# A change to a kernel

A Trainium2 kernel in raw Bass. Each change is traced through the code before it is run; then its result is given, and at the end why.

## The inputs

From the reference program:

~~~python
D_MODEL = 1024
BATCH = 1
SEQ = 512
DEPTH = 2
N_MIXERS = 2
N_MLA_LAYERS = (DEPTH + 1) // 2
N_SWA_LAYERS = DEPTH // 2
N_DENSE_LAYERS = (DEPTH + 1) // 2
N_MOE_LAYERS = DEPTH // 2
MLA_HEADS = 8
MLA_Q_RANK = 256
MLA_KV_RANK = 256
MLA_NOPE_DIM = 128
MLA_ROPE_DIM = 64
MLA_V_DIM = 128
MLA_QK_DIM = MLA_NOPE_DIM + MLA_ROPE_DIM
MLA_DOWN_DIM = MLA_Q_RANK + MLA_KV_RANK + MLA_ROPE_DIM
ROPE_THETA = 10000.0
SWA_Q_HEADS = 16
SWA_KV_HEADS = 4
SWA_GROUP = SWA_Q_HEADS // SWA_KV_HEADS
SWA_HEAD_DIM = 64
SWA_WINDOW = 128
SWA_Q_DIM = SWA_Q_HEADS * SWA_HEAD_DIM
SWA_KV_DIM = SWA_KV_HEADS * SWA_HEAD_DIM
SWA_QKV_DIM = SWA_Q_DIM + 2 * SWA_KV_DIM
BLOCK = 128
FFN_DIM = 2816
N_EXPERTS = 8
TOP_K = 2
EXPERT_DIM = 2048
EPS = 1e-6
NEG_INF = -1e30
kernel_name = "hybrid_mla_swa_moe_encoder"
_drawn_inputs = setup_inputs
def setup_inputs(seed: int = 0) -> dict:
    key = jax.random.key(seed)
    ks = iter(jax.random.split(key, 32))
    def nrm(shape, fan_in):
        return jax.random.normal(next(ks), shape, jnp.float32) * (fan_in ** -0.5)
    def gain(shape):
        return 1.0 + 0.02 * jax.random.normal(next(ks), shape, jnp.float32)
    NA, NS, ND, NM = N_MLA_LAYERS, N_SWA_LAYERS, N_DENSE_LAYERS, N_MOE_LAYERS
    D = D_MODEL
    return {
        "x": jax.random.normal(next(ks), (BATCH, SEQ, D), jnp.float32),
        "mla_norm": gain((NA, D)),
        "mla_w_dqkv": nrm((NA, D, MLA_DOWN_DIM), D),
        "mla_q_norm": gain((NA, MLA_Q_RANK)),
        "mla_w_uq": nrm((NA, MLA_Q_RANK, MLA_HEADS, MLA_QK_DIM), MLA_Q_RANK),
        "mla_kv_norm": gain((NA, MLA_KV_RANK)),
        "mla_w_uk": nrm((NA, MLA_KV_RANK, MLA_HEADS, MLA_NOPE_DIM), MLA_KV_RANK),
        "mla_w_uv": nrm((NA, MLA_KV_RANK, MLA_HEADS, MLA_V_DIM), MLA_KV_RANK),
        "mla_w_o": nrm((NA, MLA_HEADS * MLA_V_DIM, D), MLA_HEADS * MLA_V_DIM),
        "swa_norm": gain((NS, D)),
        "swa_w_qkv": nrm((NS, D, SWA_QKV_DIM), D),
        "swa_sink": 0.5 * jax.random.normal(next(ks), (NS, SWA_Q_HEADS), jnp.float32),
        "swa_w_o": nrm((NS, SWA_Q_DIM, D), SWA_Q_DIM),
        "ffn_norm": gain((ND, D)),
        "ffn_w_gate": nrm((ND, D, FFN_DIM), D),
        "ffn_w_up": nrm((ND, D, FFN_DIM), D),
        "ffn_w_down": nrm((ND, FFN_DIM, D), FFN_DIM),
        "moe_norm": gain((NM, D)),
        "moe_router": nrm((NM, D, N_EXPERTS), D),
        "moe_w_gate": nrm((NM, N_EXPERTS, D, EXPERT_DIM), D),
        "moe_w_up": nrm((NM, N_EXPERTS, D, EXPERT_DIM), D),
        "moe_w_down": nrm((NM, N_EXPERTS, EXPERT_DIM, D), EXPERT_DIM),
        "final_norm": gain((D,)),
    }
def setup_inputs(seed=0):
    import zlib
    import numpy as np
    out = dict(_drawn_inputs(seed))
    spreads = {}
    factors = {'mla_norm': 4.83,
     'mla_q_norm': 5.288,
     'mla_kv_norm': 5.035,
     'final_norm': 8.0,
     'swa_norm': 8.0,
     'swa_sink': 8.0,
     'ffn_norm': 8.0,
     'moe_norm': 6.196}
    for name, (base, spread) in spreads.items():
        noise = np.random.default_rng([zlib.crc32(name.encode()), seed]).standard_normal(out[name].shape)
        drawn = base * np.exp(spread * noise) if base else spread * noise
        out[name] = __import__('jax').numpy.asarray(drawn.astype(out[name].dtype))
    for name, factor in factors.items():
        out[name] = (out[name] * factor).astype(out[name].dtype)
    return out
~~~

## The kernel

This version passes the check below. Parts that the changes do not touch are left out, as marked.

~~~python
from contextlib import ExitStack
import numpy as np
import concourse.bass as bass
from concourse import mybir
F32 = mybir.dt.float32
F32R = mybir.dt.float32r
I32 = mybir.dt.int32
ALU = mybir.AluOpType
ACT = mybir.ActivationFunctionType
AXX = mybir.AxisListType.X
P = 128
S = 512
D = 1024
NT = S // P
KD = D // P
EPS = 1e-6
QR = 256
KVR = 256
NOPE = 128
ROPE = 64
HEADS = 8
QK = NOPE + ROPE
DOWN = QR + KVR + ROPE
MLA_SCALE = QK ** -0.5
KVH = 4
GRP = 4
HD = 64
QH = KVH * GRP
SCALE8 = 8.0
SWA_SCALE = HD ** -0.5
WIN = 128
SPAN = 3 * P
FFN = 2816
NE = 8
ED = 2048
FB = 256
FEW = 32
FFN_STEPS = FFN // FB
MOE_STEPS = ED // FB
FFN_TOTAL = 2 * FFN_STEPS
CAP = S
BASE = 16640
def build_trunk(nc, a, out):
    hn_d = nc.dram_tensor("hn_rows", [S, D], F32, kind="Internal").ap()
    y_d = nc.dram_tensor("expert_rows", [2 * S, D], F32, kind="Internal").ap()
    def at(name, shape, offset, dt=F32):
        return nc.alloc_sbuf_tensor_at(name, shape, dt, offset=offset)
    class Region:
        def __init__(self, start, end):
            self.at, self.end = start, end
        def __call__(self, name, shape, dt=F32):
            size = int(np.prod(shape[1:])) * 4
            x = at(name, shape, self.at, dt)
            self.at += (size + 31) // 32 * 32
            assert self.at <= self.end, (name, self.at, self.end)
            return x
    fixed = Region(BASE, 229344)
    H = fixed("H", [P, NT, D])
    GB = [fixed("gain_a", [P, D]), fixed("gain_b", [P, D])]
    XG = [fixed("rows_a", [P, D]), fixed("rows_b", [P, D])]
    IDN = fixed("identity", [P, P])
    TRI = fixed("earlier", [P, P])
    ONES = fixed("ones", [P, P])
    small = lambda n, w, dt=F32: fixed(n, [P, w], dt)
    SS, SD, RS = small("mean_square", NT), small("std", NT), small("rstd", NT)
    EPSC = small("eps", 1)
    CNT = small("counts", NE + 1, I32)
    LST = small("slot_tokens", NE * NT, I32)
    LSM = small("slot_rows", NE * NT, I32)
    LSG = small("slot_gather", NE * NT, I32)
    G12 = small("gates", 2 * NT)
    AREA = fixed.at
# ... lines 73 to 76 left out
    m_wo = at("mla_wo", [P, HEADS, D], AREA)
# ... lines 78 to 92 left out
    m_oT = r("mla_oT", [P, HEADS, S])
# ... lines 94 to 110 left out
    RAW = r.at
    ROUTED = AREA + 4 * KD * S + 2048
# ... lines 113 to 123 left out
    GAP = 8192
    s_xT = at("swa_xT_hi", [P, KD, S], AREA, F32R)
    s_xl = at("swa_xT_lo", [P, KD, S], RAW + 4 * GAP, F32R)
    PARTS = (RAW, RAW + 6 * GAP, RAW + 10 * GAP)
    assert 4 * KD * 512 == 2 * GAP
    s_w = [at(f"w_qkv{i}", [P, KD, 512], o) for i, o in enumerate(PARTS)]
    s_wl = [at(f"w_qkv_lo{i}", [P, KD, 512], o, F32R) for i, o in enumerate(PARTS)]
    s_wh = [at(f"w_qkv_hi{i}", [P, KD, 512], RAW + o * GAP, F32R) for i, o in enumerate((12, 8, 2))]
    s_wo = [at(f"swa_wo{c}", [P, GRP, D], PARTS[c]) for c in range(2)]
    r = Region(ROUTED, RAW)
    s_s = [r(f"swa_scores{i}", [P, GRP, SPAN]) for i in range(2)]
    s_o = at("swa_oT", [P, 2, GRP, S], RAW + 4 * GAP)
    r = Region(RAW + 8 * GAP, PARTS[2])
    s_p = [r(f"swa_probs{i}", [P, GRP, SPAN]) for i in range(2)]
    r = Region(RAW + 12 * GAP, RAW + 14 * GAP)
    s_pT = [r(f"swa_probsT{i}", [P, 3, GRP, P]) for i in range(2)]
    r = Region(RAW + 14 * GAP, 229344)
    s_q = r("swa_qT", [P, 2, GRP, S])
    s_k = r("swa_kT", [P, 2, S])
    s_v = r("swa_v", [P, NT, KVH * HD])
    s_dist = r("distance", [P, SPAN])
    s_snk, s_sk8 = r("sink", [P, QH]), r("sink8", [P, QH])
    s_mx, s_nm = r("swa_max", [P, 16 * GRP]), r("swa_neg", [P, 16 * GRP])
    s_es, s_sm = r("swa_esink", [P, 16 * GRP]), r("swa_sum", [P, 16 * GRP])
    s_rc = r("swa_rcp", [P, 16 * GRP])
    r = Region(AREA, RAW)
    g_xT = r("moe_xT", [P, KD, S])
    g_rt = r("router", [P, KD, NE])
    g_c = r("route_consts", [P, 2, NT, NE])
    rt = lambda n, k=NE: r(n, [P, NT, k])
    g_sc = r("slot_consts", [P, P + NE * NT + 2 * NT])
    assert r.at <= ROUTED
    g_lg, g_eq, g_w1, g_l2, g_w2 = (rt(n) for n in ("lg", "eq", "w1", "l2", "w2"))
    g_oh = r("choices", [P, 2, NT, NE])
    g_o1, g_o2 = g_oh[:, 0, :, :], g_oh[:, 1, :, :]
    g_m = r("chosen", [P, (NT + 1) * NE])
# ... lines 160 to 170 left out
    y_out = [r(f"out{i}", [P, D]) for i in range(2)]
    ctx = ExitStack()
    with ctx:
        PS = ctx.enter_context(nc.psum_tensor("PS", [P, 8, 512], F32))
        sem = lambda n: ctx.enter_context(nc.semaphore(n))
        ld_h = [sem(f"ld_h{t}") for t in range(NT)]
        ld_id, ld_gain, ld_wd, ld_tab, ld_uq, ld_uk, ld_uv, ld_mwo = (
            sem(n) for n in ("ld_id", "ld_gain", "ld_wd", "ld_tab", "ld_uq", "ld_uk", "ld_uv", "ld_mwo"))
        ld_sw = [sem(f"ld_sw{c}") for c in range(3)]
        ld_sc, ld_swo, ld_route = (sem(n) for n in ("ld_sc", "ld_swo", "ld_route"))
        gain_b = sem("gain_b_loaded")
        chain = sem("dve_chain")
        ss_ready, std_ready, xn_ready, xT_tr, xT_ev = (
            sem(n) for n in ("ss_ready", "std_ready", "xn_ready", "xT_tr", "xT_ev"))
        eps_set, wkr_ready, wqr_ready = sem("eps_set"), sem("wkr_ready"), sem("wqr_ready")
        dq_done, sq_done, cstd, cn_ready, ct_tr, ct_ev, kr_done, kr_ready = (
            sem(n) for n in ("dq_done", "sq_done", "cstd", "cn_ready", "ct_tr", "ct_ev", "kr_done", "kr_ready"))
        pj_lo, qs_ready, qh_ready, ks_ready, kh_ready = (
            sem(n) for n in ("pj_lo", "qs_ready", "qh_ready", "ks_ready", "kh_ready"))
# ... lines 190 to 200 left out
        q_done, q_ev, sv_done, sv_ev, ss_done, st_ready, sm_ready, se_done, sp_ready, st_tr, spt_ev, spv_done, so_ev = (
            sem(n) for n in ("q_done", "q_ev", "sv_done", "sv_ev", "ss_done", "st_ready", "sm_ready", "se_done",
                             "sp_ready", "st_tr", "spt_ev", "spv_done", "so_ev"))
# ... lines 204 to 215 left out
        WIDE = (0, 1, 2, 3)
        X_BANKS = ((4, 5), (6, 7))
        QK_CHUNKS = (8, 9, 0, 1, 2, 3, 4, 5, 6, 7)
        U_MOE, S_MOE = 2, FFN_TOTAL
        ONE, TWO, FEWER = (1, False), (2, False), (1, True)
        def shares(kind, k):
            nt, few = kind
            return (k,) if nt == 1 and not few else (k // 2, k // 2)
        def steps(eng, s0, par0, n, step, more):
            assert more or n % 2
            step(s0, par0, 0, True)
            step(s0 + 1, 1 - par0, 1, True)
            with eng.Fori(0, (n - 2) // 2) as j:
                step(s0 + (j * 2 + 2), par0, 2, True)
                step(s0 + (j * 2 + 3), 1 - par0, 2, True)
            if n % 2:
                step(s0 + (n - 1), par0, 2, more)
        def by_count(eng, n, body):
            with eng.If(n > P + FEW):
                body(TWO)
            with eng.Else():
                with eng.If(n > P):
                    body(FEWER)
                with eng.Else():
                    body(ONE)
        @block.sync
        def _(sp):
            def gain(dst, src, s):
                sp.dma_start(dst, src.partition_broadcast(P)).then_inc(s, 16)
            xt = a["x"].rearrange("b (t p) d -> (b t) p d", p=P)
            wd = a["mla_w_dqkv"][0].rearrange("(k p) n -> p k n", p=P)
# ... lines 247 to 260 left out
            gain(GB[1][:, :], a["ffn_norm"][0], gain_b)
            sp.dma_start(TRI[:, :], a["earlier"]).then_inc(ld_route, 16)
            sp.dma_start(ONES[:, :], a["ones"]).then_inc(ld_route, 16)
            sp.wait_ge(dq_done, NT)
            sp.wait_ge(kr_done, 1)
            sp.wait_ge(wqr_ready, 6)
            sp.dma_start(m_wo[:, :, :], a["mla_w_o"][0].rearrange("(h p) n -> p h n", p=P)).then_inc(ld_mwo, 16)
            sp.wait_ge(xn_ready, NT)
            gain(GB[0][:, :], a["swa_norm"][0], ld_gain)
            def load_g(s, par, rows):
                for i in range(2):
                    sp.wait_ge(lo_g, s * 2 + (i + 1))
                    sp.dma_start(f_rg[par][i][:, :, :], rows(i)).then_inc(raw_g[par][i], 16)
            def load_d(s, par, down):
                sp.wait_ge(lo_d, s + 1)
                sp.dma_start(f_rd[par][:, :, :], down).then_inc(raw_d[par], 16)
            sp.wait_ge(pv_done, HEADS)
            def ffn_g(s):
                load_g(s, s % 2, lambda i: a["ffn_gu"][s % FFN_STEPS, i])
# ... lines 280 to 291 left out
                    sp.dma_start(s_w[c][:, k:k + 4, :], wq[:, k:k + 4, c * 512:(c + 1) * 512]).then_inc(ld_sw[c], 16)
            sp.wait_ge(out_free, 2)
            sp.dma_start(s_dist[:, :], a["distance"]).then_inc(ld_sc, 16)
            gain(s_snk[:, :], a["swa_sink"][0], ld_sc)
            wo = a["swa_w_o"].rearrange("(c r p) n -> p c r n", c=2, r=GRP)
            sp.wait_ge(xn_ready, 3 * NT)
            gain(GB[1][:, :], a["moe_norm"][0], gain_b)
            for c in range(2):
                sp.wait_ge(q_done, 4 * c + 6)
                sp.dma_start(s_wo[c][:, :, :], wo[:, c]).then_inc(ld_swo, 16)
            sp.wait_ge(q_done, 10)
            sp.dma_start(g_rt[:, :, :], a["moe_router"][0].rearrange("(k p) n -> p k n", p=P)).then_inc(ld_route, 16)
            sp.dma_start(g_c[:, :, :, :], a["route_consts"]).then_inc(ld_route, 16)
            sp.dma_start(g_sc[:, :], a["slot_consts"]).then_inc(ld_route, 16)
            for t in range(NT):
                sp.wait_ge(xn_ready, 3 * NT + t + 1)
                sp.dma_start(hn_d[t * P:(t + 1) * P, :], XG[t % 2][:, :]).then_inc(hn_st[t % 2], 16)
            sp.wait_ge(wo_add, 4 * NT)
            def expert_gu(e, f):
                return lambda i: a["moe_gu"][bass.ds(e, 1), f, i].rearrange("o p k f -> (o p) k f")
            def expert_down(e, f):
                return a["moe_down"][bass.ds(e, 1), f].rearrange("o p c n -> (o p) c n")
# ... lines 314 to 316 left out
                    def loads():
                        if few:
                            sp.wait_ge(gu_done, s * 2 + 6)
                        over = f + 2 >= MOE_STEPS
                        load_g(s + 2, f % 2, expert_gu(nxt if over else e, (f + 2) % MOE_STEPS))
                    def loads_down():
                        if few or f == 0:
                            sp.wait_ge(down_done, s + 2)
                        over = f + 1 == MOE_STEPS
                        load_d(s + 1, (f + 1) % 2, expert_down(nxt if over else e, (f + 1) % MOE_STEPS))
# ... lines 327 to 333 left out
            def second_loads(s):
                sp.wait_ge(gu_done, s * 2 + 4)
                load_g(s + 1, 1, lambda i: a["moe_gu"][0, 1, i])
                sp.wait_ge(down_done, s + 1)
                load_d(s, 0, a["moe_down"][0, 0])
            def experts(sfirst, turn):
                second_loads(sfirst)
                if turn == 0:
                    sp.wait_ge(cnt_ready, 1)
                with sp.Fori(0, NE) as e:
                    nxt = sp.snap((e + 1) % NE, min_val=0, max_val=NE - 1)
                    if turn:
                        expert_loads(e, nxt, sfirst, False)
                    else:
                        n = sp.value_load(CNT[0:1, bass.ds(e, 1)], min_val=0, max_val=CAP)
                        by_count(sp, n, lambda kind: expert_loads(e, nxt, sfirst, kind == FEWER))
# ... lines 350 to 369 left out
        def _(pe):
            pe.sem_inc(gu_done, 4)
            pe.sem_inc(down_done, 2)
            pe.wait_ge(ld_id, 16)
            def x_transpose(norm, phase, t, banks, emptied=None):
                pe.wait_ge(xn_ready, NT * norm + t + 1)
                for hf in range(2):
                    i = 2 * t + hf
                    if i >= len(banks):
                        if emptied is None:
                            pe.wait_ge(xT_ev, 2 * NT * phase + i - len(banks) + 1)
                        else:
                            pe.wait_ge(emptied, i - len(banks) + 1)
                    for k in range(4):
                        c = 4 * hf + k
                        last = pe.transpose(PS[:, banks[i % len(banks)], k * P:(k + 1) * P],
                                            XG[t % 2][:, c * P:(c + 1) * P], IDN[:, :])
                    last.then_inc(xT_tr, 1)
            def passes(dst, xh, xl, wh, wl, start, stop):
                pe.matmul(dst, xh, wh, start=start, stop=False)
                pe.matmul(dst, xh, wl, start=False, stop=False)
                return pe.matmul(dst, xl, wh, start=False, stop=stop)
# ... lines 392 to 464 left out
                if h + 1 < HEADS:
                    scores(h + 1)
                if h:
                    pe.wait_ge(o_ev, h)
                pe.wait_ge(pt_ev, NT * h + NT)
                for c in range(NT):
                    last = pe.matmul(PS[:, 7, :], m_v[:, c, h * P:(h + 1) * P], m_pT[b][:, c, :],
                                     start=c == 0, stop=c == NT - 1)
                last.then_inc(pv_done, 1)
            def out_projection(phase, oT, w, behind):
                for i in range(2 * NT):
                    t, n = i // 2, i % 2
                    if i >= 4:
                        pe.wait_ge(wo_add, 2 * NT * phase + i - 3)
                    for c in range(8):
                        last = pe.matmul(PS[:, i % 4, :], oT(c)[:, t * P:(t + 1) * P],
                                         w(c)[:, n * 512:(n + 1) * 512], start=c == 0, stop=c == 7)
                    last.then_inc(wo_done, 1)
                    if i % 2 and t:
                        behind(t - 1)
                behind(NT - 1)
            pe.wait_ge(o_ev, HEADS)
            pe.wait_ge(ld_mwo, 16)
            out_projection(0, lambda c: m_oT[:, c, :], lambda c: m_wo[:, c, :],
                           lambda t: None)
            def unit_x(t, banks=None):
                for hf in range(2):
                    for k in range(4):
                        c = 4 * hf + k
                        last = pe.transpose(PS[:, (banks or X_BANKS[t])[hf], k * P:(k + 1) * P],
                                            XG[t][:, c * P:(c + 1) * P], IDN[:, :])
                    last.then_inc(xu_tr[t], 1)
            def unit(u, s0, par0, n, kind, source, more, free, before_last, b_behind_a=False):
                nt, few = kind
# ... lines 499 to 507 left out
                def to_columns(s):
                    for t in range(nt):
                        pe.wait_ge(h_ready, s * 4 + (1 if few else (t + 1) * four[0]))
                        for c in range(2):
                            last = pe.transpose(PS[:, 6 + t, c * P:(c + 1) * P], f_h[t][:, c * P:(c + 1) * P],
                                                IDN[:, :])
                        last.then_inc(ht_tr, two[0])
                def few_to_columns(s):
                    pe.wait_ge(h_ready, s * 4 + 4)
                    for c in range(2):
                        last = pe.transpose(PS[:, 7, c * P:(c + 1) * P], f_h[1][:, c * P:(c + 1) * P], IDN[:, :])
                    last.then_inc(ht_tr, two[0])
# ... lines 520 to 573 left out
            def ffn_x():
                pe.wait_ge(xn_ready, NT + 3)
                unit_x(0)
# ... lines 577 to 579 left out
                def source(t, u=u):
                    pe.wait_ge(xn_ready, NT + 2 * u + t + 1)
                def free(u=u):
                    if u:
                        pe.wait_ge(out_free, u)
                unit(u, u * FFN_STEPS, u * FFN_STEPS % 2, FFN_STEPS, TWO, source, u == 0, free,
                     (lambda: x_transpose(2, 1, 0, (4, 5, 6, 7))) if u else ffn_x, u == 0)
            def swa_v(t):
                pe.wait_ge(sx_lo, 2 * t + 2)
                if t >= 2:
                    pe.wait_ge(sv_ev, t - 1)
                tok, col = slice(t * P, (t + 1) * P), slice(KVH * HD, 2 * KVH * HD)
                for k in range(KD):
                    last = passes(PS[:, 4 + t % 2, 0:KVH * HD], s_xT[:, k, tok], s_xl[:, k, tok],
                                  s_wh[2][:, k, col], s_wl[2][:, k, col], k == 0, k == KD - 1)
                last.then_inc(sv_done, 1)
# ... lines 596 to 626 left out
            def swa_keys(i):
                return [kt for kt in (i % NT - 1, i % NT, i % NT + 1) if 0 <= kt < NT]
            def swa_values(i):
                g = i // NT
                half, keys = g % 2, swa_keys(i)
                pe.wait_ge(spt_ev, i + 1)
                if i:
                    pe.wait_ge(so_ev, i)
                for j, kt in enumerate(keys):
                    last = pe.matmul(PS[half * HD:half * HD + HD, 7, :], s_v[:, kt, g * HD:(g + 1) * HD],
                                     s_pT[i % 2][:, j, :, :].rearrange("p r q -> p (r q)"),
                                     start=j == 0, stop=j == len(keys) - 1)
                last.then_inc(spv_done, 1)
# ... lines 640 to 649 left out
                for j in range(len(swa_keys(i))):
                    for r_ in range(GRP):
                        last = pe.transpose(PS[:, 4 + j, r_ * P:(r_ + 1) * P],
                                            s_p[i % 2][:, r_, j * P:(j + 1) * P], IDN[:, :])
                last.then_inc(st_tr, 1)
                if i:
                    swa_values(i - 1)
            swa_values(15)
            pe.wait_ge(so_ev, 16)
            pe.wait_ge(ld_swo, 32)
            def logits(t):
                pe.wait_ge(xT_ev, 4 * NT + 2 * t + 2)
                for k in range(KD):
                    last = pe.matmul(PS[:, 0, t * NE:(t + 1) * NE], g_xT[:, k, t * P:(t + 1) * P], g_rt[:, k, :],
                                     start=k == 0, stop=k == KD - 1)
                return last
            def moe_x(t):
                if t == NT - 1:
                    pe.wait_ge(ld_route, 80)
                    pe.wait_ge(wo_add, 2 * NT + 6)
                    for t2 in range(t):
                        logits(t2)
                x_transpose(3, 2, t, (6, 7))
            out_projection(1, lambda c: s_o[:, c // GRP, c % GRP, :], lambda c: s_wo[c // GRP][:, c % GRP, :],
                           moe_x)
            logits(NT - 1).then_inc(lg_done, 1)
            pe.wait_ge(m_ready, 1)
            pe.matmul(PS[:, 5, 0:(NT + 1) * NE], TRI[:, :], g_m[:, :], start=True, stop=False)
            for back in range(1, NT + 1):
                last = pe.matmul(PS[:, 5, back * NE:(NT + 1) * NE], ONES[:, :], g_m[:, 0:(NT + 1 - back) * NE],
                                 start=False, stop=back == NT)
            last.then_inc(rk_done, 1)
            for i in range(2 * NT):
                pe.wait_ge(hot_ready, i + 1)
# ... lines 684 to 687 left out
            def expert(e, turn, kind):
                def source(t):
                    pe.wait_ge(xg_ready[t], e * 16 + 16 * (NE * turn + 1))
                def free():
                    pe.wait_ge(yo_ready, e * 2 + (2 * NE * turn + 2))
                def next_x():
                    pe.wait_ge(xg_ready[0], e * 16 + 16 * (NE * turn + 2))
                    unit_x(0)
                unit(e + (U_MOE + NE * turn), e * MOE_STEPS + (S_MOE + turn * NE * MOE_STEPS), 0, MOE_STEPS, kind,
                     source, True, free, next_x)
# ... lines 698 to 707 left out
        def _(act):
            def copy(dst, src):
                return act.activation(dst, src, ACT.Copy)
            def std(norm, t):
                act.wait_ge(ss_ready, NT * norm + t + 1)
                act.activation(SD[:, t:t + 1], SS[:, t:t + 1], ACT.Sqrt, bias=EPSC[:, :]).then_inc(std_ready, 1)
            def x_evict(phase, xT, t, banks):
                for hf in range(2):
                    act.wait_ge(xT_tr, 2 * NT * phase + 2 * t + hf + 1)
                    copy(xT[:, 4 * hf:4 * hf + 4, t * P:(t + 1) * P],
                         PS[:, banks[(2 * t + hf) % len(banks)], :].rearrange("p (k q) -> p k q", k=4)).then_inc(xT_ev, 1)
            def stds_and_x(norm, phase, xT, banks):
                for t in range(NT):
                    std(norm, t)
                    if t:
                        x_evict(phase, xT, t - 1, banks)
                x_evict(phase, xT, NT - 1, banks)
            act.wait_ge(eps_set, 1)
            def c_std(t):
                act.wait_ge(dq_done, t + 1)
                for i in range(2):
                    act.activation(m_junk[:, i, :], PS[:, 4 + t % 2, i * QR:(i + 1) * QR], ACT.Square,
                                   accum_out=m_sq[:, 2 * t + i:2 * t + i + 1]).then_inc(sq_done, 1)
                act.wait_ge(sq_done, 2 * t + 2)
                act.activation(m_sd[:, 2 * t:2 * t + 2], m_sq[:, 2 * t:2 * t + 2], ACT.Sqrt, scale=1.0 / QR,
                               bias=EPSC[:, :]).then_inc(cstd, 1)
# ... lines 734 to 745 left out
            for half in range(2):
                copy(m_kr[half * ROPE:(half + 1) * ROPE, :], m_t1[:, :]).then_inc(kh_ready, 1)
            for i in range(2 * NT):
                act.wait_ge(v_done, i + 1)
                copy(m_v[:, i // 2, (i % 2) * 512:(i % 2 + 1) * 512], PS[:, i % 4, :]).then_inc(v_ev, 1)
            def project_evict(h):
                if h >= 2:
                    act.wait_ge(sc_done, NT * (h - 1))
                act.wait_ge(pj_done, 3 * h + 2)
                copy(m_qn[h % 2][:, :], PS[:, 4, :]).then_inc(pj_ev, 1)
                act.wait_ge(pj_done, 3 * h + 3)
                copy(m_kn[h % 2][:, :], PS[:, 5, :]).then_inc(pj_ev, 1)
                act.wait_ge(qs_ready, h + 1)
                copy(m_qr[h % 2][0:ROPE, :], m_t1[:, :]).then_inc(qh_ready, 1)
            def o_evict(h):
                act.wait_ge(pv_done, h + 1)
                copy(m_oT[:, h, :], PS[:, 7, :]).then_inc(o_ev, 1)
            project_evict(0)
            for h in range(HEADS):
# ... lines 765 to 783 left out
            def qkv_high(c):
                act.wait_ge(ld_sw[c], 32)
                for k in range(0, KD, 4):
                    copy(s_wh[c][:, k:k + 4, :], s_w[c][:, k:k + 4, :]).then_inc(sw_hi, 1)
            def hi_gu(s, par):
                for i in range(2):
                    act.wait_ge(raw_g[par][i], s * 8 + (16 - 8 * par))
                    act.wait_ge(gu_done, s * 2 + 2)
                    copy(f_hg[par][:, 4 * i:4 * i + 2, :], f_rg[par][i][:, 0:2, :])
                    copy(f_hg[par][:, 4 * i + 2:4 * i + 4, :], f_rg[par][i][:, 2:4, :]).then_inc(hi_g, 1)
            def unit_x_high(u, t, banks=None):
                for hf in range(2):
                    act.wait_ge(xu_tr[t], u * 2 + (hf + 1))
                    copy(f_xh[:, 4 * hf:4 * hf + 4, t * P:(t + 1) * P],
                         PS[:, (banks or X_BANKS[t])[hf], :].rearrange("p (k q) -> p k q", k=4))\
                        .then_inc(xhi_ev[t], 1)
            def unit(u, s0, par0, n, kind, more, before_last, behind_x=None):
                nt, few = kind
                two, four = shares(kind, 2), shares(kind, 4)
# ... lines 803 to 808 left out
                def hidden_T(s):
                    for t in range(nt):
                        act.wait_ge(ht_tr, s * 2 + (t + 1) * two[0])
                        copy(f_hh[:, t, :, :], PS[:, 6 + t, 0:2 * P].rearrange("p (c q) -> p c q", c=2))\
                            .then_inc(hth_done, 2 if few else two[0])
                def step(s, par, which, nxt):
# ... lines 815 to 825 left out
                    if few:
                        act.wait_ge(gu_done, s * 2 + 6)
                        copy(f_cb[0:FEW, :], PS[FEW:2 * FEW, 5, 0:FB])
                        copy(f_cb[2 * FEW:3 * FEW, :], PS[3 * FEW:P, 5, 0:FB]).then_inc(sg_done, 1)
                    act.wait_ge(raw_d[par], s * 8 + (16 - 8 * par))
                    act.wait_ge(down_done, s + 1)
                    copy(f_hd[par][:, 0, :], f_rd[par][:, 0, :])
                    if few:
                        act.wait_ge(h_ready, s * 4 + 2)
                        act.activation(f_sb, f_gb[:, 0:FB], ACT.Silu).then_inc(sg_done, 2)
                    copy(f_hd[par][:, 1, :], f_rd[par][:, 1, :]).then_inc(hi_d, 1)
                steps(act, s0, par0, n, step, more)
                hidden_T(s0 + (n - 1))
# ... lines 839 to 847 left out
            def swa_v_evict(t):
                act.wait_ge(sv_done, t + 1)
                copy(s_v[:, t, :], PS[:, 4 + t % 2, 0:KVH * HD]).then_inc(sv_ev, 1)
            x_evict(1, s_xT, 1, (4, 5, 6, 7))
            for t in range(2, NT):
# ... lines 853 to 860 left out
            for i, chunk in enumerate(QK_CHUNKS):
# ... lines 862 to 864 left out
                dst = s_q[:, chunk // GRP, chunk % GRP, :] if chunk < 8 else s_k[:, chunk - 8, :]
                copy(dst, PS[:, i % 4, :]).then_inc(q_ev, 1)
            def swa_probs(i):
                t = i % NT
                w = (min(NT, t + 2) - max(0, t - 1)) * P
                act.wait_ge(sm_ready, i + 1)
                if i >= 2:
                    act.wait_ge(st_tr, i - 1)
                for r_ in range(GRP):
                    act.activation(s_p[i % 2][:, r_, 0:w], s_s[i % 2][:, r_, 0:w], ACT.Exp, scale=SWA_SCALE,
                                   bias=s_nm[:, GRP * i + r_:GRP * i + r_ + 1],
                                   accum_out=s_sm[:, GRP * i + r_:GRP * i + r_ + 1])
                c = slice(GRP * i, GRP * i + GRP)
                act.activation(s_es[:, c], s_es[:, c], ACT.Exp, scale=SWA_SCALE).then_inc(se_done, 1)
            def swa_o_evict(i):
                t, half, c = i % NT, (i // NT) % 2, i // NT // 2
                act.wait_ge(spv_done, i + 1)
                rows = slice(half * HD, half * HD + HD)
                copy(s_o[rows, c, :, t * P:(t + 1) * P],
                     PS[rows, 7, :].rearrange("p (r q) -> p r q", r=GRP)).then_inc(so_ev, 1)
            swa_probs(0)
            swa_probs(1)
            for i in range(16):
                t = i % NT
                nk = min(NT, t + 2) - max(0, t - 1)
                act.wait_ge(st_tr, i + 1)
                if i >= 2:
                    act.wait_ge(spv_done, i - 1)
                for j in range(nk):
                    last = copy(s_pT[i % 2][:, j, :, :], PS[:, 4 + j, :].rearrange("p (r q) -> p r q", r=GRP))
                last.then_inc(spt_ev, 1)
                if i + 2 < 16:
                    swa_probs(i + 2)
                if i:
                    swa_o_evict(i - 1)
            swa_o_evict(15)
            stds_and_x(3, 2, g_xT, (6, 7))
            act.wait_ge(d_ready, 1)
            act.activation(g_e[:, :], g_d[:, :], ACT.Exp).then_inc(e_ready, 1)
            hi_gu(S_MOE, 0)
            act.wait_ge(cnt_ready, 1)
            def expert(e, turn, kind):
                u = e + (U_MOE + NE * turn)
                s0 = e * MOE_STEPS + (S_MOE + turn * NE * MOE_STEPS)
                unit(u, s0, 0, MOE_STEPS, kind, True, lambda: unit_x_high(u + 1, 0))
# ... lines 910 to 932 left out
        def _(dve):
# ... lines 934 to 936 left out
            def link(ins):
                count[0] += 1
                ins.then_inc(chain, 1)
                dve.wait_ge(chain, count[0])
            tt, ts, stt = dve.tensor_tensor, dve.tensor_scalar, dve.scalar_tensor_tensor
            def mean_square(t, squares=None):
                if squares is None:
                    squares = PS[:, 4:6, :].rearrange("p b n -> p (b n)")
                dve.tensor_tensor_reduce(out=squares, in0=H[:, t, :], in1=H[:, t, :],
                                         scale=1.0 / D, scalar=0.0, op0=ALU.mult, op1=ALU.add,
                                         accum_out=SS[:, t:t + 1]).then_inc(ss_ready, 1)
            def rstd(norm, t):
                dve.wait_ge(std_ready, NT * norm + t + 1)
                link(dve.reciprocal(RS[:, t:t + 1], SD[:, t:t + 1]))
            def rows(t, gain_, dst=None):
                return stt((dst or XG[t % 2])[:, :], H[:, t, :], RS[:, t:t + 1], gain_[:, :], ALU.mult, ALU.mult)
            def lo_part(dst, src, hi):
                return tt(dst, src, hi.bitcast(F32), ALU.subtract)
            dve.memset(EPSC[:, :], EPS).then_inc(eps_set, 1)
            for t in range(NT):
# ... lines 957 to 963 left out
                if t >= 2:
                    dve.wait_ge(xT_tr, 2 * (t - 1))
                rows(t, GB[0]).then_inc(xn_ready, 1)
            dve.wait_ge(ld_tab, 48)
            for t in range(NT):
# ... lines 969 to 975 left out
            def rope():
                tt(m_t1[:, :], PS[0:ROPE, 6, :], m_tab[0:ROPE, :], ALU.mult)
                link(tt(m_t2[:, :], PS[ROPE:P, 6, :], m_tab[ROPE:P, :], ALU.mult))
                return tt(m_t1[:, :], m_t1[:, :], m_t2[:, :], ALU.add)
# ... lines 980 to 983 left out
            def rope_head(h):
# ... lines 985 to 992 left out
                for i, (hi, lo) in enumerate(((m_qn, m_qnl), (m_kn, m_knl))):
                    dve.wait_ge(pj_ev, 2 * h + i + 1)
                    lo_part(lo[h % 2][:, :], PS[:, 4 + i, :], hi[h % 2][:, :]).then_inc(pj_lo, 1)
                dve.wait_ge(qh_ready, h + 1)
                lo_part(m_qr[h % 2][ROPE:P, :], m_t1[:, :], m_qr[h % 2][0:ROPE, :]).then_inc(qr_ready, 1)
            def normalise(h, qt):
                i = NT * h + qt
                dve.wait_ge(ex_done, i + 1)
                link(dve.reciprocal(m_rc[:, i:i + 1], m_sm[:, i:i + 1]))
                ts(m_p[h % 2][:, qt, :], m_p[h % 2][:, qt, :], m_rc[:, i:i + 1], None, ALU.mult).then_inc(pn_ready, 1)
            rope_head(0)
            for h in range(HEADS):
                for qt in range(NT):
                    i = NT * h + qt
                    dve.wait_ge(sc_done, i + 1)
                    link(dve.reduce_max(m_mx[:, i:i + 1], PS[:, qt, :], AXX))
                    ts(m_nm[:, i:i + 1], m_mx[:, i:i + 1], -MLA_SCALE, None, ALU.mult).then_inc(nm_ready, 1)
                    if qt:
                        normalise(h, qt - 1)
                normalise(h, NT - 1)
                if h + 1 < HEADS:
                    rope_head(h + 1)
            def add_projection(phase, norm, then):
                for t in range(NT):
                    for n_ in range(2):
                        i, c = 2 * t + n_, slice(n_ * 512, (n_ + 1) * 512)
                        dve.wait_ge(wo_done, 2 * NT * phase + i + 1)
                        tt(H[:, t, c], H[:, t, c], PS[:, i % 4, :], ALU.add).then_inc(wo_add, 1)
                    dve.wait_ge(wo_add, 2 * NT * phase + 2 * t + 2)
                    if t:
                        dve.wait_ge(ss_ready, NT * norm + t)
                    mean_square(t)
                    rstd(norm, t)
                    then(t)
            def qkv_low(c, order):
                for k in range(0, KD, 4):
                    dve.wait_ge(sw_hi, 2 * order + k // 4 + 1)
                    lo_part(s_wl[c][:, k:k + 4, :], s_w[c][:, k:k + 4, :], s_wh[c][:, k:k + 4, :]).then_inc(sw_lo, 1)
            def swa_x_low(t, banks):
                for hf in range(2):
                    dve.wait_ge(xT_ev, 2 * NT + 2 * t + hf + 1)
                    k, tok = slice(4 * hf, 4 * hf + 4), slice(t * P, (t + 1) * P)
                    lo_part(s_xl[:, k, tok], PS[:, banks[hf], :].rearrange("p (k q) -> p k q", k=4),
                            s_xT[:, k, tok]).then_inc(sx_lo, 1)
            def lo_gu(s, par):
                for i in range(2):
                    dve.wait_ge(hi_g, s * 2 + (i + 1))
                    for j in range(2):
                        k = slice(4 * i + 2 * j, 4 * i + 2 * j + 2)
                        last = lo_part(f_lg[par][:, k, :], f_rg[par][i][:, 2 * j:2 * j + 2, :], f_hg[par][:, k, :])
                    last.then_inc(lo_g, 1)
            def unit_x_low(u, t, banks=None):
                for hf in range(2):
                    dve.wait_ge(xhi_ev[t], u * 2 + (hf + 1))
                    k, tok = slice(4 * hf, 4 * hf + 4), slice(t * P, (t + 1) * P)
                    lo_part(f_xl[:, k, tok], PS[:, (banks or X_BANKS[t])[hf], :].rearrange("p (k q) -> p k q", k=4),
                            f_xh[:, k, tok]).then_inc(xlo_ev[t], 1)
# ... lines 1050 to 1064 left out
                def hidden_T(s):
                    for t in range(nt):
                        dve.wait_ge(hth_done, s * 2 + (t + 1) * two[0])
                        lo_part(f_hl[:, t, :, :], PS[:, 6 + t, 0:2 * P].rearrange("p (c q) -> p c q", c=2),
                                f_hh[:, t, :, :]).then_inc(htl_done, two[0])
                def few_hidden_T(s):
                    dve.wait_ge(ht_tr, s * 2 + 2)
                    dve.tensor_copy(f_hbT[:, :, :], PS[:, 7, 0:2 * P].rearrange("p (c q) -> p c q", c=2)[:, :, 0:FEW])\
                        .then_inc(htl_done, 1)
# ... lines 1074 to 1104 left out
            def ffn_rows(t):
                rows(t, GB[1]).then_inc(xn_ready, 1)
            def swa_rows(t):
                rstd(2, t)
                if t >= 2:
                    dve.wait_ge(xT_tr, 2 * NT + 2 * (t - 1))
                rows(t, GB[0]).then_inc(xn_ready, 1)
            def swa_square(t):
                if t:
                    dve.wait_ge(ss_ready, NT * 2 + t)
                mean_square(t, GB[1][:, :])
            def swa_rows_early():
                dve.wait_ge(out_free, 1)
                dve.wait_ge(xu_tr[1], 4)
                dve.wait_ge(ld_gain, 32)
                for t in range(2):
                    swa_square(t)
                for t in range(2):
                    swa_rows(t)
            add_projection(0, 1, lambda t: ffn_rows(t) if t < 2 else None)
            def ffn_rows_late():
                for t in range(2):
                    dve.wait_ge(xu_tr[t], 2)
                    ffn_rows(2 + t)
            def swa_x_first():
                dve.wait_ge(lo_d, FFN_TOTAL + 2)
                swa_x_low(0, (4, 5))
# ... lines 1132 to 1174 left out
            def swa_normalise(i):
                t = i % NT
                w = (min(NT, t + 2) - max(0, t - 1)) * P
                c = slice(GRP * i, GRP * i + GRP)
                dve.wait_ge(se_done, i + 1)
                link(tt(s_mx[:, c], s_sm[:, c], s_es[:, c], ALU.add))
                link(dve.reciprocal(s_rc[:, c], s_mx[:, c]))
                for r_ in range(GRP):
                    last = ts(s_p[i % 2][:, r_, 0:w], s_p[i % 2][:, r_, 0:w], s_rc[:, GRP * i + r_:GRP * i + r_ + 1],
                              None, ALU.mult)
                last.then_inc(sp_ready, 1)
# ... lines 1186 to 1192 left out
            def moe_rows(t):
                if t >= 2:
                    dve.wait_ge(xT_tr, 4 * NT + 2 * (t - 1))
                    dve.wait_ge(hn_st[t % 2], 16)
                rows(t, GB[1]).then_inc(xn_ready, 1)
            add_projection(1, 3, moe_rows)
            dve.wait_ge(ld_route, 80)
            dve.memset(g_m[:, NT * NE:], 0.0)
            wide = lambda x: x[:, :].unsqueeze(2).to_broadcast((P, NT, NE))
# ... lines 1202 to 1205 left out
            def pick(lg, m, eq, w, first, oh):
                link(dve.reduce_max(m[:, :], lg[:, :, :], AXX))
                link(tt(eq[:, :, :], lg[:, :, :], wide(m), ALU.is_equal))
                link(tt(w[:, :, :], eq[:, :, :], rev, ALU.mult))
                link(dve.reduce_max(first[:, :], w[:, :, :], AXX))
                link(tt(oh[:, :, :], rev, wide(first), ALU.is_equal))
# ... lines 1212 to 1214 left out
            tt(g_m[:, 0:NT * NE].rearrange("p (t e) -> p t e", t=NT), g_o1[:, :, :], g_o2[:, :, :], ALU.add).then_inc(m_ready, 1)
            tt(g_d[:, :], g_m2[:, :], g_m1[:, :], ALU.subtract).then_inc(d_ready, 1)
            dve.wait_ge(e_ready, 1)
            link(ts(g_s1[:, :], g_e[:, :], 1.0, None, ALU.add))
# ... lines 1219 to 1244 left out
            link(ts(LSM[:, :], LST[:, :], 2 * S - 1, None, ALU.min))
            ts(LSG[:, :], LSM[:, :], 1, None, ALU.arith_shift_right).then_inc(lsg_ready, 1)
            unit_x_low(U_MOE, 0)
            lo_gu(S_MOE, 0)
            def expert(e, turn, kind):
                u = e + (U_MOE + NE * turn)
                unit(u, e * MOE_STEPS + (S_MOE + turn * NE * MOE_STEPS), 0, MOE_STEPS, kind, True,
                     lambda: unit_x_low(u + 1, 0))
# ... lines 1253 to 1259 left out
            def final_rows(t):
                rstd(4, t)
                if t == 0:
                    dve.wait_ge(ld_gain, 48)
                if t >= 2:
                    dve.wait_ge(o_st[t % 2], 16)
                rows(t, GB[0], y_out[t % 2]).then_inc(fo_ready, 1)
            for t in range(NT):
                dve.wait_ge(y_ld[t % 2], 16 * (t // 2 + 1))
# ... lines 1269 to 1282 left out
        def _(pool):
            def with_swapped(dst, src, s):
                h_ = ROPE // 2
                pool.tensor_copy(dst[..., 0:ROPE], src).then_inc(s, 1)
                pool.tensor_copy(dst[..., ROPE:ROPE + h_], src[..., h_:ROPE]).then_inc(s, 1)
                pool.tensor_copy(dst[..., ROPE + h_:P], src[..., 0:h_]).then_inc(s, 1)
            pool.wait_ge(ld_wd, 64)
            with_swapped(m_wkr[:, :, :], m_wd[:, :, QR + KVR:DOWN], wkr_ready)
            pool.wait_ge(ld_uq, 16)
            for c in range(2):
                with_swapped(m_wqr[:, c, :, :], m_uq[:, c, :, NOPE:QK], wqr_ready)
            offset = lambda ap: bass.IndirectOffsetOnAxis(ap=ap, axis=0)
            pool.wait_ge(lsg_ready, 1)
            for i in range(2):
                pool.wait_ge(hn_st[i], 16 * NT // 2)
            def gather(k, t):
                e, turn = k % NE, min(k // NE, 1)
                pool.wait_ge(xu_tr[t], 2 * (U_MOE + k))
                if k:
                    pool.wait_ge(xg_ready[t], 16 * k)
                j = NT * e + 2 * turn + t
                pool.indirect_dma_start(out=XG[t][:, :], out_offset=None, in_=hn_d,
                                        in_offset=offset(LSG[:, j:j + 1])).then_inc(xg_ready[t], 16)
            def scatter(k):
                e, turn = k % NE, k // NE
                pool.wait_ge(yo_ready, 2 * k + 4)
                for t in range(2):
                    j = NT * e + 2 * turn + t
                    pool.indirect_dma_start(out=y_d, out_offset=offset(LST[:, j:j + 1]), in_=GB[1 - t][:, :],
                                            in_offset=None, bounds_check=2 * S - 1, oob_is_err=False)\
                        .then_inc(y_st[t], 16)
                for t in range(2):
                    pool.wait_ge(y_st[t], 16 * (k + 1))
                pool.sem_inc(y_free, 1)
            def experts(turn):
                if turn == 0:
                    gather(0, 0)
                gather(NE * turn, 1)
                for k in range(NE * turn, NE * turn + NE):
                    gather(k + 1, 0)
                    if (k + 1) % NE:
                        gather(k + 1, 1)
                    scatter(k)
# ... lines 1326 to 1354 left out
    def gate_up(gate, up, blocks):
        both = np.stack([np.asarray(gate), np.asarray(up)], -2)
        n = both.shape[0]
        x = both.reshape(n, 2, KD // 2, P, 2, blocks, FB)
        return x.transpose(0, 5, 1, 3, 2, 4, 6).reshape(n, blocks, 2, P, KD // 2, 2 * FB)
    def down(w, blocks):
        w = np.asarray(w)
        return w.reshape(w.shape[0], blocks, 2, P, D).transpose(0, 1, 3, 2, 4)
# ... lines 1363 to 1369 left out
    wo = np.asarray(inputs["swa_w_o"])[0]
    got["swa_w_o"] = wo.reshape(2, 2, GRP, HD, D).transpose(0, 2, 1, 3, 4).reshape(QH * HD, D)
    return {n: np.ascontiguousarray(x) for n, x in got.items()}
def kernel(**inputs):
    import concourse.bacc as bacc
    from concourse.bass_utils import run_bass_kernel_spmd
    nc = bacc.Bacc("TRN2", target_bir_lowering=False, num_devices=1)
    arrays, args = {}, {}
    for name, x in {**laid_out(inputs), **constants()}.items():
        arrays[f"in_{name}"] = x
        args[name] = nc.dram_tensor(f"in_{name}", x.shape, mybir.dt.from_np(x.dtype), kind="ExternalInput").ap()
    out = nc.dram_tensor("out", (1, S, D), F32, kind="ExternalOutput").ap()
    build_trunk(nc, args, out)
    r = run_bass_kernel_spmd(nc, [arrays], core_ids=[0])
    return r.results[0]["out"]
~~~

## The check

Each version is built for the chip and then run in the instruction-level simulator with its race detector on. The run must end, and the outputs must be finite and agree with the reference within bounds. A version can fail by a data race, a semaphore race, a deadlock, NaN or inf, wrong values, a read of memory that it has not written, or a refusal by the build. The simulator fills memory that was never written with NaN and refuses most reads of bytes that still belong to an earlier tile.

## Change 1, to the kernel above

~~~diff
--- before.py
+++ after.py
@@ -130,9 +130,13 @@
     s_wl = [at(f"w_qkv_lo{i}", [P, KD, 512], o, F32R) for i, o in enumerate(PARTS)]
     s_wh = [at(f"w_qkv_hi{i}", [P, KD, 512], RAW + o * GAP, F32R) for i, o in enumerate((12, 8, 2))]
     s_wo = [at(f"swa_wo{c}", [P, GRP, D], PARTS[c]) for c in range(2)]
+    s_wol = [at(f"swa_wo_lo{c}", [P, GRP, D], PARTS[c], F32R) for c in range(2)]
+    s_woh = [at(f"swa_wo_hi{c}", [P, GRP, D], o, F32R) for c, o in enumerate((RAW + 2 * GAP, PARTS[2]))]
     r = Region(ROUTED, RAW)
     s_s = [r(f"swa_scores{i}", [P, GRP, SPAN]) for i in range(2)]
-    s_o = at("swa_oT", [P, 2, GRP, S], RAW + 4 * GAP)
+    s_o = at("swa_oT_hi", [P, 2, GRP, S], RAW + 4 * GAP, F32R)
+    s_or = at("swa_oT", [P, 2, GRP, S], AREA)
+    s_ol = at("swa_oT_lo", [P, 2, GRP, S], AREA, F32R)
     r = Region(RAW + 8 * GAP, PARTS[2])
     s_p = [r(f"swa_probs{i}", [P, GRP, SPAN]) for i in range(2)]
     r = Region(RAW + 12 * GAP, RAW + 14 * GAP)
@@ -146,8 +150,8 @@
     s_mx, s_nm = r("swa_max", [P, 16 * GRP]), r("swa_neg", [P, 16 * GRP])
     s_es, s_sm = r("swa_esink", [P, 16 * GRP]), r("swa_sum", [P, 16 * GRP])
     s_rc = r("swa_rcp", [P, 16 * GRP])
-    r = Region(AREA, RAW)
-    g_xT = r("moe_xT", [P, KD, S])
+    g_xT = at("moe_xT", [P, KD, S], RAW + 8 * GAP)
+    r = Region(AREA + 4 * KD * S, RAW)
     g_rt = r("router", [P, KD, NE])
     g_c = r("route_consts", [P, 2, NT, NE])
     rt = lambda n, k=NE: r(n, [P, NT, k])
@@ -177,7 +181,9 @@
         ld_id, ld_gain, ld_wd, ld_tab, ld_uq, ld_uk, ld_uv, ld_mwo = (
             sem(n) for n in ("ld_id", "ld_gain", "ld_wd", "ld_tab", "ld_uq", "ld_uk", "ld_uv", "ld_mwo"))
         ld_sw = [sem(f"ld_sw{c}") for c in range(3)]
-        ld_sc, ld_swo, ld_route = (sem(n) for n in ("ld_sc", "ld_swo", "ld_route"))
+        ld_swo = [sem(f"ld_swo{c}") for c in range(2)]
+        ld_sc, ld_route = (sem(n) for n in ("ld_sc", "ld_route"))
+        swo_hi, swo_lo, so_lo = sem("swo_hi"), sem("swo_lo"), sem("so_lo")
         gain_b = sem("gain_b_loaded")
         chain = sem("dve_chain")
         ss_ready, std_ready, xn_ready, xT_tr, xT_ev = (
@@ -298,7 +304,7 @@
             gain(GB[1][:, :], a["moe_norm"][0], gain_b)
             for c in range(2):
                 sp.wait_ge(q_done, 4 * c + 6)
-                sp.dma_start(s_wo[c][:, :, :], wo[:, c]).then_inc(ld_swo, 16)
+                sp.dma_start(s_wo[c][:, :, :], wo[:, c]).then_inc(ld_swo[c], 16)
             sp.wait_ge(q_done, 10)
             sp.dma_start(g_rt[:, :, :], a["moe_router"][0].rearrange("(k p) n -> p k n", p=P)).then_inc(ld_route, 16)
             sp.dma_start(g_c[:, :, :, :], a["route_consts"]).then_inc(ld_route, 16)
@@ -471,22 +477,21 @@
                     last = pe.matmul(PS[:, 7, :], m_v[:, c, h * P:(h + 1) * P], m_pT[b][:, c, :],
                                      start=c == 0, stop=c == NT - 1)
                 last.then_inc(pv_done, 1)
-            def out_projection(phase, oT, w, behind):
+            def out_projection(phase, product, behind):
                 for i in range(2 * NT):
                     t, n = i // 2, i % 2
                     if i >= 4:
                         pe.wait_ge(wo_add, 2 * NT * phase + i - 3)
                     for c in range(8):
-                        last = pe.matmul(PS[:, i % 4, :], oT(c)[:, t * P:(t + 1) * P],
-                                         w(c)[:, n * 512:(n + 1) * 512], start=c == 0, stop=c == 7)
+                        last = product(PS[:, i % 4, :], c, slice(t * P, (t + 1) * P), slice(n * 512, (n + 1) * 512))
                     last.then_inc(wo_done, 1)
                     if i % 2 and t:
                         behind(t - 1)
                 behind(NT - 1)
             pe.wait_ge(o_ev, HEADS)
             pe.wait_ge(ld_mwo, 16)
-            out_projection(0, lambda c: m_oT[:, c, :], lambda c: m_wo[:, c, :],
-                           lambda t: None)
+            out_projection(0, lambda dst, c, tok, col: pe.matmul(
+                dst, m_oT[:, c, tok], m_wo[:, c, col], start=c == 0, stop=c == HEADS - 1), lambda t: None)
             def unit_x(t, banks=None):
                 for hf in range(2):
                     for k in range(4):
@@ -656,7 +661,8 @@
                     swa_values(i - 1)
             swa_values(15)
             pe.wait_ge(so_ev, 16)
-            pe.wait_ge(ld_swo, 32)
+            pe.wait_ge(so_lo, 16)
+            pe.wait_ge(swo_lo, 4)
             def logits(t):
                 pe.wait_ge(xT_ev, 4 * NT + 2 * t + 2)
                 for k in range(KD):
@@ -670,8 +676,9 @@
                     for t2 in range(t):
                         logits(t2)
                 x_transpose(3, 2, t, (6, 7))
-            out_projection(1, lambda c: s_o[:, c // GRP, c % GRP, :], lambda c: s_wo[c // GRP][:, c % GRP, :],
-                           moe_x)
+            out_projection(1, lambda dst, c, tok, col: passes(
+                dst, s_o[:, c // GRP, c % GRP, tok], s_ol[:, c // GRP, c % GRP, tok],
+                s_woh[c // GRP][:, c % GRP, col], s_wol[c // GRP][:, c % GRP, col], c == 0, c == 7), moe_x)
             logits(NT - 1).then_inc(lg_done, 1)
             pe.wait_ge(m_ready, 1)
             pe.matmul(PS[:, 5, 0:(NT + 1) * NE], TRI[:, :], g_m[:, :], start=True, stop=False)
@@ -880,8 +887,12 @@
                 t, half, c = i % NT, (i // NT) % 2, i // NT // 2
                 act.wait_ge(spv_done, i + 1)
                 rows = slice(half * HD, half * HD + HD)
-                copy(s_o[rows, c, :, t * P:(t + 1) * P],
-                     PS[rows, 7, :].rearrange("p (r q) -> p r q", r=GRP)).then_inc(so_ev, 1)
+                for dst in (s_o, s_or):
+                    last = copy(dst[rows, c, :, t * P:(t + 1) * P], PS[rows, 7, :].rearrange("p (r q) -> p r q", r=GRP))
+                last.then_inc(so_ev, 1)
+            def wo_high(c, half):
+                act.wait_ge(ld_swo[c], 16)
+                copy(s_woh[c][:, 2 * half:2 * half + 2, :], s_wo[c][:, 2 * half:2 * half + 2, :]).then_inc(swo_hi, 1)
             swa_probs(0)
             swa_probs(1)
             for i in range(16):
@@ -897,6 +908,8 @@
                     swa_probs(i + 2)
                 if i:
                     swa_o_evict(i - 1)
+                if i in (4, 7, 10, 13):
+                    wo_high((i - 4) // 6, (i - 4) // 3 % 2)
             swa_o_evict(15)
             stds_and_x(3, 2, g_xT, (6, 7))
             act.wait_ge(d_ready, 1)
@@ -1291,6 +1304,19 @@
             pool.wait_ge(ld_uq, 16)
             for c in range(2):
                 with_swapped(m_wqr[:, c, :, :], m_uq[:, c, :, NOPE:QK], wqr_ready)
+            def pool_low(dst, src, hi, s, n):
+                pool.tensor_tensor(dst, src, hi.bitcast(F32), ALU.subtract).then_inc(s, 1)
+                pool.wait_ge(s, n)
+            for i in range(16):
+                t, half, c = i % NT, (i // NT) % 2, i // NT // 2
+                pool.wait_ge(so_ev, i + 1)
+                at_i = (slice(half * HD, half * HD + HD), c, slice(0, GRP), slice(t * P, (t + 1) * P))
+                pool_low(s_ol[at_i], s_or[at_i], s_o[at_i], so_lo, i + 1)
+                if i in (4, 7, 10, 13):
+                    j = (i - 4) // 3
+                    c, k = j // 2, slice(2 * (j % 2), 2 * (j % 2) + 2)
+                    pool.wait_ge(swo_hi, j + 1)
+                    pool_low(s_wol[c][:, k, :], s_wo[c][:, k, :], s_woh[c][:, k, :], swo_lo, j + 1)
             offset = lambda ap: bass.IndirectOffsetOnAxis(ap=ap, axis=0)
             pool.wait_ge(lsg_ready, 1)
             for i in range(2):
~~~

### Trace

1. Hunks in order.
- Layout: `s_wol[c]` is laid on `s_wo[c]`. `s_woh` goes to RAW+2·GAP and RAW+10·GAP. `s_o` becomes F32R at its old place. `s_or` and `s_ol` both sit at AREA.
- `g_xT` moves from AREA to RAW+8·GAP. The routing region now starts at AREA+16384.
- Semaphores: `ld_swo` becomes two; `swo_hi`, `swo_lo`, `so_lo` are new.
- SP: each output weight load increments its own `ld_swo[c]`.
- PE: `out_projection` takes a `product` function. Phase 1 uses `passes` after `so_lo` 16 and `swo_lo` 4.
- ACT: `swa_o_evict` copies bank 7 twice; `wo_high` runs at i = 4, 7, 10, 13.
- Pool: 16 subtractions for the attention output and four for the weights.

2. Byte map from RAW, G = 8192. A `[P, GRP, D]` tile is 4·1024·4 = 16384 = 2G. `s_wo` holds 0–2G and 6–8G, `s_woh` 2–4G and 10–12G, `s_o` 4–6G. `s_p` holds 8G to 8G+12288, and `s_pT` starts at 12G. The concurrently live pieces are disjoint. At AREA, `s_or` takes 2·4·512·4 = 16384 bytes and ends where `g_rt` starts. `s_s` starts at ROUTED, 2048 bytes further. The old region put `g_rt` after `g_xT`, also 16384 bytes, so the routing addresses and the assertion are unchanged.

3. Do the new tiles overwrite live QKV data? `s_woh[0]` covers `s_wh[2]`, read by `swa_v` and chunks 8 and 9. `s_woh[1]` covers `s_w[2]`/`s_wl[2]`, with the same readers. `s_or` covers `s_xT`. ACT writes all three only after `swa_v_evict` waited on `sv_done` and after the eviction loop over all ten `QK_CHUNKS`. Its exact wait is left out, but its copy reads each finished product bank. DVE's reads of `s_xT` precede `sx_lo`, which PE waited on before those matmuls. Ordered.

4. Weight loads: c=0 waits `q_done` 6, after chunks 8, 9, 0, 1, 2, 3, so part 0 is free. c=1 waits 10, so part 1 is free. Each load gives 16 to its own semaphore and `wo_high` waits 16, so neither load can stand in for the other. No printed wait on the old single `ld_swo` remains.

5. `wo_high` indices: i=4 gives (0,0); i=7 gives (0,1); i=10 gives (1,0); i=13 gives 9//6=1 and 3%2=1. Pool has j = 0, 1, 2, 3, giving the same c and half. At j=0 Pool waits `swo_hi` 1, then overwrites rows 0–1 of `s_wo[0]`; ACT later reads rows 2–3, disjoint. At j=3 it waits 4, after ACT's read of the last half. Input and output of the in-place subtraction name the same elements in the same order, so each is read before it is replaced. Both low tiles are complete at `swo_lo` 4.

6. Attention output. i=0: ACT waits `spv_done` 1, copies bank 7 rows 0–63 to `s_o`, then to `s_or`, and increments `so_ev` on the second. Could the first copy be unfinished? The Trainium skill's PSUM page makes ScalarE's queue strict FIFO and says an engine-attached update fires on completion, so the second copy's increment stands behind both. PE waits `so_ev` before reusing bank 7, so the second bank read is covered too. Pool's wait `i + 1` matches. Middle trip i=6: t=2, half=1, c=0, partitions 64–127. Last, i=15: t=3, half=1, c=1. Pool's formulas equal ACT's. All 2·2·4 pieces are filled, so PE reads no unwritten part of `s_ol`.

7. Is Pool legal here? Both inputs and the output are SBUF, with equal start partitions, and no PSUM operand appears. The operands are four-byte, with at most three dimensions. `hi.bitcast(F32)` mirrors DVE's `lo_part`, and the output is F32R, so the matmul operand comes from an F32R-typed write. The GPSIMD page warns of stale reads across cores between Pool instructions. Here each core reads its own partitions, written by ACT or DMA, and each subtraction is followed by a wait anyway.

8. Deadlock? Pool at i=4 needs `so_ev` 5 (ACT trip 5) and `swo_hi` 1 (ACT trip 4). ACT's `wo_high(0,0)` needs only SP's load, which waits `xn_ready` 12 and `q_done`, all earlier. ACT never waits on Pool in the printed lines. Pool's last piece needs `swa_o_evict(15)`, which follows PE's `swa_values(15)`; PE waits `so_lo` only after issuing that. Pool's later `lsg_ready` comes after routing, which needs the projection, and Pool has already finished its part. No cycle.

9. Phase 0 product: start at c=0, stop at HEADS−1=7, same operands. Phase 1: `passes` sets start only on the first of 24 matmuls and stop on the last. `c // GRP` is 0 or 1, and slices are 128 tokens by 512 columns, one bank. hi·hi + hi·lo + lo·hi leaves out only lo·lo, as in `swa_v`. The stationary and moving order matches the weight layout. `logits` still writes bank 0 only after `wo_add` 2·NT+6.

10. `g_xT` on `s_p`: PE's last read of `s_p` is the transpose at i=15. The first `x_evict(2, ...)` waits on later PE transposes, and ACT had waited `st_tr` 16. DVE's normalising writes precede `sp_ready`, hence those transposes. It is also over `s_wh[1]`, finished by `q_done` 10. No live projection operand sits at 8–10G.

11. Does a MoE prefetch hit `g_xT`? After `wo_add` 4·NT, `second_loads` can fill `f_rg[1]` and `f_rd[0]`, since `gu_done` stands at 4+44=48 and needs 22·2+4=48. That can coincide with `x_evict` and `logits(3)`. The f_ addresses are in left-out lines. Sizes hint: each `f_rg` piece is 4·512·4 = G, four of them 4G; the two `f_rd` are 2G. `s_xl` at 4–6G is first written after `lo_d` FFN_TOTAL+2, which fits `f_rd` there and `f_rg` at 0–4G. That would leave 8–10G to a hi/lo compute tile, written only after `e_ready` and so after `lg_done`. The evidence points to no overlap, but no printed line proves it.

12. Other later users of AREA: the expert x tiles are filled after gathers, which follow `lsg_ready` and so the projection. PE's reads of `s_ol` are done by then. Semaphores grow by four; the full count is not printed.

13. Forecast: no fault follows from the printed lines. The riskiest access is the moved `g_xT` against early MoE raw loads, closed only by the inferred layout. The riskiest printed access is PE's read of `s_ol`, closed by `pe.wait_ge(so_lo, 16)`. A pass is expected; if it fails, a race on `g_xT` is likeliest.

Verdict before the run: it passes the check (chance of passing: 86 in 100).

### Result

The version passed the check.

## Why change 1 passed

A near version failed with a data race:

~~~text
RaceCondition: Serialization hazard (Pool instruction with Q7 core 0 reading SBUF partitions 64-79 then Pool instruction with Q7 core 4 reading SBUF partitions 64-79): the earlier instruction is Pool instruction #19 and engine Pool is only synchronized with Pool instructions through #13 when the current instruction issues; two Q7 cores both reading, or both writing, the same 16 SBUF partitions at the same time can corrupt data and hang the Pool engine (seen on trn2 hardware). Make the Pool engine wait for the earlier instruction's completion before it issues the current one.
Earlier instruction:
[cut]
~~~

From that version to this one:

~~~diff
--- before.py
+++ after.py
@@ -1305,16 +1305,17 @@
             for c in range(2):
                 with_swapped(m_wqr[:, c, :, :], m_uq[:, c, :, NOPE:QK], wqr_ready)
-            def pool_low(dst, src, hi, s):
+            def pool_low(dst, src, hi, s, n):
                 pool.tensor_tensor(dst, src, hi.bitcast(F32), ALU.subtract).then_inc(s, 1)
+                pool.wait_ge(s, n)
             for i in range(16):
                 t, half, c = i % NT, (i // NT) % 2, i // NT // 2
                 pool.wait_ge(so_ev, i + 1)
                 at_i = (slice(half * HD, half * HD + HD), c, slice(0, GRP), slice(t * P, (t + 1) * P))
-                pool_low(s_ol[at_i], s_or[at_i], s_o[at_i], so_lo)
+                pool_low(s_ol[at_i], s_or[at_i], s_o[at_i], so_lo, i + 1)
                 if i in (4, 7, 10, 13):
                     j = (i - 4) // 3
                     c, k = j // 2, slice(2 * (j % 2), 2 * (j % 2) + 2)
                     pool.wait_ge(swo_hi, j + 1)
-                    pool_low(s_wol[c][:, k, :], s_wo[c][:, k, :], s_woh[c][:, k, :], swo_lo)
+                    pool_low(s_wol[c][:, k, :], s_wo[c][:, k, :], s_woh[c][:, k, :], swo_lo, j + 1)
             offset = lambda ap: bass.IndirectOffsetOnAxis(ap=ap, axis=0)
             pool.wait_ge(lsg_ready, 1)
~~~

The new Pool subtractions alternate between two partition spans. `s_ol[at_i]` covers 64 partitions and starts at 64 when `half` is 1, while `s_wol[c][:, k, :]` covers all 128 from 0. By the settled rule, Q7 cores count from the operand's start partition. So core 0 serves 64–79 in a `half` 1 piece, and core 4 serves 64–79 in a weight piece.

Within one trip the code mixes them at i = 4, 7 and 13, where `half` is 1; at i = 10 it is 0 and that trip's two maps agree. `pool.wait_ge(s, n)` after every `tensor_tensor` holds the next Pool instruction until the last has finished. The counts are exact: `i + 1` on `so_lo` and `j + 1` on `swo_lo`, semaphores that only Pool raises in the printed lines.

The near version lacks that wait. Its message names core 0 and then core 4, both reading 64–79. The pair is likely the i = 4 output piece and the first weight piece. The waits on `so_ev` and `swo_hi` show ACT's progress, not completion of Pool's preceding subtraction. That two cores on the same 16 partitions are a hazard comes from the message and the settled fact. That consecutive Pool instructions form no barrier comes from the Trainium skill's GPSIMD page.

On a chip. No chip run of this version is shown, and a pass in the simulator leaves that open.

The trace in hindsight. The forecast was right. Step 7 decided it, but only through its closing clause, "each subtraction is followed by a wait anyway".

Its reason "each core reads its own partitions" is false: at i = 4 core 0 reads 64–79, which core 4 reads in the weight piece. Step 7 considered only stale reads, so it treated the essential wait as spare, and step 13 ranked other accesses as riskiest.

The remaining counts recompute correctly: 16384-byte tiles, `gu_done` 48, 24 matmuls, four more semaphores.

Step 11 rested on left-out addresses and inferred sizes; step 3 partly on a left-out wait. The pass settles, for the simulator only, the `g_xT` overlap; it settles the semaphore total too.

To carry over. When Pool compute work with different start partitions is added, map each operand's 16-partition blocks to Q7 cores from its own start.
